# A change to a kernel

A Trainium2 kernel in raw Bass. Each change is traced through the code before it is run; then its result is given, and at the end why.

## The inputs

From the reference program:

~~~python
D_MODEL = 1024
BATCH = 1
SEQ = 512
DEPTH = 2
GRID_W = 64
CTX_LEN = 256
HEAD_DIM = 64
ROPE_THETA = 10000.0
Q_BLOCK = 128
MLA_HEADS = 8
MLA_Q_RANK = 256
MLA_KV_RANK = 128
MLA_NOPE = 64
MLA_ROPE = 32
MLA_V = 64
SWA_HEADS = 8
SWA_KV_HEADS = 2
SWA_GROUP = SWA_HEADS // SWA_KV_HEADS
WINDOW = 128
DIFF_HEADS = D_MODEL // (2 * HEAD_DIM)
D_FF = 2816
ALPHA = (2 * DEPTH) ** 0.25
BETA = (8 * DEPTH) ** -0.25
LN_EPS = 1e-5
RMS_EPS = 1e-6
NEG_INF = -1e30
N_EVEN = (DEPTH + 1) // 2
N_ODD = DEPTH // 2
EVEN_Q_SIZES = (MLA_Q_RANK, SWA_HEADS * HEAD_DIM)
EVEN_KV_SIZES = (MLA_KV_RANK, MLA_ROPE, SWA_KV_HEADS * HEAD_DIM, SWA_KV_HEADS * HEAD_DIM)
EVEN_Q_COLS = sum(EVEN_Q_SIZES)
EVEN_IN = EVEN_Q_COLS + sum(EVEN_KV_SIZES)
EVEN_OUT = MLA_HEADS * MLA_V + SWA_HEADS * HEAD_DIM
DIFF_QK_COLS = DIFF_HEADS * 2 * HEAD_DIM
ODD_IN = 3 * DIFF_QK_COLS
ODD_OUT = DIFF_HEADS * 2 * HEAD_DIM
DEPTH_2 = 1
SSM_WIDTH = D_MODEL // 2
SSM_GROUP = 16
SSM_STATE = 64
DT_MIN = 1e-3
def setup_inputs(seed=0):
    out = dict(first_inputs(seed))
    for name, value in second_inputs(seed + 1).items():
        if name != "x":
            out[name + "_2"] = value
    return out
def setup_inputs(seed=0):
    import zlib
    import numpy as np
    out = dict(_drawn_inputs(seed))
    spreads = {}
    factors = {'b_mod': 7.227,
     'ln1_g': 2.992,
     'ln1_b': 2.835,
     'ln2_g': 3.077,
     'ffn_conv_b': 8.0,
     'mla_q_norm': 8.0,
     'mla_w_qb': 5.814,
     'mla_kv_norm': 8.0,
     'swa_sink': 31.842,
     'diff_lam_q1': 8.0,
     'diff_lam_k1': 5.751,
     'diff_lam_q2': 38.0,
     'diff_lam_k2': 64.0,
     'diff_subln_g': 64.0,
     'mix_norm_g_2': 2.919,
     'ssm_lam_re_2': 200.0,
     'q_norm_g_2': 29.467,
     'k_norm_g_2': 30.691,
     'cmp_pe_2': 12.269,
     'ffn_norm_g_2': 13.573,
     'ln2_b': 4.091,
     'ssm_lam_im_2': 42.776,
     'ssm_b_re_2': 57.928,
     'ssm_b_im_2': 57.464,
     'ssm_c_re_2': 57.408,
     'ssm_c_im_2': 57.296,
     'ssm_log_dt_2': 44.368}
    for name, (base, spread) in spreads.items():
        noise = np.random.default_rng([zlib.crc32(name.encode()), seed]).standard_normal(out[name].shape)
        drawn = base * np.exp(spread * noise) if base else spread * noise
        out[name] = jnp.asarray(drawn.astype(out[name].dtype))
    for name, factor in factors.items():
        out[name] = (out[name] * factor).astype(out[name].dtype)
    return out
~~~

## The kernel

This version passes the check below. Parts that the changes do not touch are left out, as marked.

~~~python
import math
from contextlib import ExitStack
import numpy as np
import concourse.bass as bass
from concourse import mybir
F32 = mybir.dt.float32
F32R = mybir.dt.float32r
I32 = mybir.dt.int32
ALU = mybir.AluOpType
ACT = mybir.ActivationFunctionType
AX_X = mybir.AxisListType.X
P = 128
D = 1024
KD = D // P
S, L = 512, 256
T = S + L
D_FF = 2816
MF = D_FF // P
GRID_W = 64
HD = 64
MLA_H, NOPE, ROPE = 8, 64, 32
# ... lines 22 to 34 left out
CHUNK = 1024
W_RING = 4
R_RING = 3
HALF = 12
PLAIN = ("mod", "w_qb", "w_kvb", "cmp1", "cmp2")
PS_RING = 4
ALL = ((0, S, 0), (S, L, 1))
LAT = ((0, S, 0),)
TWO_PI = 2 * math.pi
def halves():
    return ((0, range(HALF)), (1, range(HALF, MF)))
def ff_chunks(f):
    w = []
    for half, ms in halves():
# ... lines 49 to 67 stand in the diff
def plan_weights():
# ... lines 69 to 75 stand in the diff
    w += [("cmp1", which, k) for which in range(2) for k in range(4)] + [("cmp2",)]
# ... lines 77 to 80 left out
def chunk_floats(key):
# ... lines 82 to 85 left out
    return {"w_qb": 768, "cmp2": 384}.get(key[0], CHUNK)
PARAMS = [("c", 16), ("b_mod", 96), ("ln1_g", 16), ("ln1_b", 16), ("ln2_g", 16), ("ln2_b", 16),
          ("conv_w", 2 * 3 * MF), ("conv_b", 2 * MF), ("q_norm", 2), ("kv_norm", 1), ("sink", 8),
# ... lines 89 to 96 stand in the diff
        out[name] = (at, n)
# ... lines 98 to 101 left out
def build(nc, io, known):
    wplan = plan_weights()
# ... lines 104 to 106 left out
    with ExitStack() as ctx:
        def sb(name, shape, dt=F32):
            return ctx.enter_context(nc.sbuf_tensor(name, shape, dt))
# ... lines 110 to 117 left out
        W = sb("W", [P, W_RING, CHUNK])
        WS = sb("WS", [P, R_RING, 2, CHUNK], F32R)
        C = sb("C", [P, C_N])
        PR = sb("PR", [P, P_N])
# ... lines 122 to 127 stand in the diff
        def const(name, rows=slice(0, P)):
            a, n = C_AT[name]
            return C[rows, a:a + n]
        def par(name, lo=0, n=None, rows=slice(0, P)):
            a, m = P_AT[name]
            return PR[rows, a + lo:a + lo + (m - lo if n is None else n)]
        def sem(name):
            return ctx.enter_context(nc.semaphore(name))
# ... lines 136 to 141 left out
        angles = sem("angles")
# ... lines 143 to 148 stand in the diff
        cmp_exped = sem("cmp_exped")
# ... lines 150 to 172 left out
        pool_step = sem("pool_step")
# ... lines 174 to 179 left out
        shared_key_spread = sem("shared_key_spread")
        condition_ready = sem("condition_ready")
# ... lines 182 to 188 left out
        psum_filled = [sem(f"psum_filled{i}") for i in range(PS_RING)]
        psum_drained = [sem(f"psum_drained{i}") for i in range(PS_RING)]
        weights_landed = [sem(f"weights_landed{i}") for i in range(W_RING)]
        steps = {"act_step": 0, "dve_step": 0, "pool_step": 0, "rounded": 0, "split": 0}
        given = {}
        def one(name, key=None):
            given[name] = given.get(name, 0) + 1
            known[name, key] = given[name]
            return 1
        def value(name, key=None):
            return known.get((name, key), 1)
        def take(key):
            known["job", key] = given["jobs"] = given.get("jobs", -1) + 1
        def slot(key):
            return known.get(("job", key), 0) % PS_RING
        def turn(key):
            return known.get(("job", key), 0) // PS_RING + 1
        def w_slot(*key):
            return w_index[key] % W_RING
        def w_turn(*key):
            return 16 * (w_index[key] // W_RING + 1)
        def w_last_job(key, *chunk):
            known["chunk", w_index[chunk]] = ("job", key)
        def last_use(*chunk):
            c = w_index[chunk]
            known["chunk", c] = ("used", c)
# ... lines 215 to 221 stand in the diff
        def parts_due(so_far, chunk):
            at = -1 if chunk is None else w_index[chunk]
            end = sum(k in s_index for k in wplan[:at + 1]) + R_RING
# ... lines 225 to 244 left out
        SQ = part(Y, 7 * T, 3, T)
        RST = part(Y, 10 * T, 2, T)
# ... lines 247 to 255 left out
        VM = part(Y, 16 * T, 6, 512)
# ... lines 257 to 268 left out
        RD = part(Y, 0, 2, S)
        SQD = part(Y, 2 * S, 2, S)
# ... lines 271 to 291 left out
        HID = part(Y, 15872, 2, P)
# ... lines 293 to 308 left out
        MXT = part(H32, 8192 + 2048, 2, S)
# ... lines 310 to 323 left out
        MLA_UNITS = [("mla", h, i) for h in range(MLA_H) for i in range(6)]
# ... lines 325 to 327 left out
                     + [("kva",), ("kr",), ("ks", 0), ("ks", 1), ("vs",)])
# ... lines 329 to 335 stand in the diff
                return [(j, None) for j in range(6)]
            near = {i - 1: "before", i: None, i + 1: "after"}
# ... lines 338 to 347 left out
        def _(sp):
# ... lines 349 to 353 left out
            for c, key in enumerate(wplan):
                if c == W_RING:
                    sp.dma_start(C[:], io["consts"]).then_inc(consts_landed, 16)
                if c >= W_RING:
                    before = wplan[c - W_RING]
                    if before in s_index:
                        sp.wait_ge(weights_split, s_index[before] + 1)
# ... lines 361 to 363 left out
                sp.dma_start(W[:, c % W_RING, 0:n], io["weights"][c][:, 0:n])\
                    .then_inc(weights_landed[c % W_RING], 16)
            sp.wait_ge(psum_drained[slot(("down", 2, 1, KD - 1))], turn(("down", 2, 1, KD - 1)))
# ... lines 367 to 369 left out
        def _(pe):
            def mm(out, lhsT, rhs, first, last):
                return pe.matmul(out, lhsT, rhs, start=first, stop=last)
# ... lines 373 to 417 left out
                w_last_job(key, *chunk)
# ... lines 419 to 437 stand in the diff
                for key, chunk in jobs:
# ... lines 439 to 453 left out
            def mean(key, name, tiles, rngs, ready=None):
                def rhs(k, lo, n):
                    return tiles(k)[:, lo:lo + n]
                take(key)
                if turn(key) > 1:
                    pe.wait_ge(psum_drained[slot(key)], turn(key) - 1)
                ps = PS[slot(key)]
                K = ready[1]
                for k in range(K):
                    ready[0](k)
                    for lo, n, _ in rngs:
                        ins = mm(ps[:, lo:lo + n], const(name), rhs(k, lo, n), k == 0, k == K - 1)
                ins.then_inc(psum_filled[slot(key)], 1)
# ... lines 467 to 474 left out
            def rotate(key, src, name="rot64", rows=slice(0, P)):
# ... lines 476 to 479 left out
                mm(ps[rows, 0:S], const(name, rows), src, True, True).then_inc(psum_filled[slot((key, "rot"))], 1)
            def attention(units, score, values, dv, also=None):
                def scores(u):
                    for t in range(2 if u[0] == "diff" else 1):
                        take((u, "scores", t))
                        if turn((u, "scores", t)) > 1:
                            pe.wait_ge(psum_drained[slot((u, "scores", t))], turn((u, "scores", t)) - 1)
                        ps = PS[slot((u, "scores", t))]
                        for c, j, n in score_runs(u):
                            q, k = score(u, t, j, n)
                            ins = mm(ps[:, c * P:(c + n) * P], q, k, True, True)
                        ins.then_inc(psum_filled[slot((u, "scores", t))], 1)
                def transposes(u, i):
                    pe.wait_ge(rows_normalised, value("rows_normalised", u))
                    take((u, "turned"))
                    if turn((u, "turned")) > 1:
                        pe.wait_ge(psum_drained[slot((u, "turned"))], turn((u, "turned")) - 1)
                    ps = PS[slot((u, "turned"))]
                    pbuf = rows_of(u, i)
                    for c in range(len(key_tiles(u))):
                        ins = pe.transpose(ps[:, c * P:(c + 1) * P], pbuf[:, c * P:(c + 1) * P],
                                           const("ident"))
                    ins.then_inc(psum_filled[slot((u, "turned"))], 1)
                def output(u, i):
                    pe.wait_ge(psum_drained[slot((u, "turned"))], turn((u, "turned")))
                    take((u, "out"))
                    if turn((u, "out")) > 1:
                        pe.wait_ge(psum_drained[slot((u, "out"))], turn((u, "out")) - 1)
                    ps = PS[slot((u, "out"))]
                    pt = turned_of(u, i)
                    tiles = key_tiles(u)
                    base = 0 if dv == P else HD * (u[1] % 2)
                    for c, (j, _) in enumerate(tiles):
                        ins = mm(ps[base:base + dv, 0:P], values(u, j), pt[:, c * P:(c + 1) * P],
                                 c == 0, c == len(tiles) - 1)
                    ins.then_inc(psum_filled[slot((u, "out"))], 1)
                for i in range(len(units) + 2):
                    if i < len(units):
                        scores(units[i])
                    if i >= 2:
                        output(units[i - 2], i - 2)
                    if 1 <= i <= len(units):
                        transposes(units[i - 1], i - 1)
                    if also and i < len(units):
                        also(i)
            def feed_forward(f, rngs):
                n = T if rngs is ALL else S
                for half, ms in halves():
                    for m in ms:
# ... lines 529 to 532 left out
                        if m > 1:
# ... lines 534 to 540 stand in the diff
                        take(key)
                        if turn(key) > 1:
                            pe.wait_ge(psum_drained[slot(key)], turn(key) - 1)
                        for c in range(2):
# ... lines 545 to 556 left out
                                ins.then_inc(weights_used, last_use(*chunk))
# ... lines 558 to 563 stand in the diff
            pe.wait_ge(consts_landed, 16)
            first_tiles([(key, ("even_in", n)) for n, key in enumerate(EVEN_JOBS[:3])], "even", HT2, ALL)
            modulation(0, EARLY)
            for n in range(3, 11):
# ... lines 568 to 573 left out
                if last[0] in ("qs", "ks", "kr"):
# ... lines 575 to 577 left out
                    else:
# ... lines 579 to 588 stand in the diff
            for g in range(KV_H):
# ... lines 590 to 602 left out
            for k in range(2):
                pe.wait_ge(weights_landed[w_slot("w_qb", k)], w_turn("w_qb", k))
# ... lines 605 to 611 left out
            pe.wait_ge(weights_landed[w_slot("w_kvb")], w_turn("w_kvb"))
# ... lines 613 to 623 left out
            def mla_score(u, t, j, n):
# ... lines 625 to 627 left out
            pe.wait_ge(shared_key_spread, value("shared_key_spread"))
            for h in range(MLA_H):
# ... lines 630 to 636 stand in the diff
                tile(("mix0", m), ("mix0", m), HT2, ALL)
            layer_norm("ln1_0", ("mix0",), ALL)
            feed_forward(0, ALL)
            layer_norm("ln2_0", ("down", 0, 1), ALL)
# ... lines 641 to 677 left out
            def diff_score(u, t, j, n):
                _, h, i = u
                r = slice(HD * t, HD * t + HD)
                return QD[r, h, i * P:(i + 1) * P], KDf[r, h, j * P:(j + n) * P]
# ... lines 682 to 688 stand in the diff
            layer_norm("ln1_1", ("mix1",), LAT)
            feed_forward(1, LAT)
            layer_norm("ln2_1", ("down", 1, 1), LAT)
            rms("mix_norm", LAT)
# ... lines 693 to 760 left out
            for which in range(2):
# ... lines 762 to 764 left out
                for g in range(2):
                    pe.wait_ge(psum_drained[slot((("kc", "vc")[which], g))], turn((("kc", "vc")[which], g)))
                take(("hidden", which))
                if turn(("hidden", which)) > 1:
                    pe.wait_ge(psum_drained[slot(("hidden", which))], turn(("hidden", which)) - 1)
                ps = PS[slot(("hidden", which))]
                for j in range(16):
                    if j % 4 == 0:
                        chunk = ("cmp1", which, j // 4)
                        pe.wait_ge(weights_landed[w_slot(*chunk)], w_turn(*chunk))
# ... lines 775 to 880 left out
        def _(act):
            def link(ins):
                n = steps["act_step"] = steps["act_step"] + 1
                ins.then_inc(act_step, 1)
                act.wait_ge(act_step, n)
            def copy_out(key, dst, rows=slice(0, P), lo=0, n=T, scale=1.0, func=ACT.Copy):
# ... lines 887 to 896 stand in the diff
                    act.wait_ge(weights_landed[c % W_RING], 16 * (c // W_RING + 1))
                    if n >= R_RING:
                        released(act, w_index[splits[n - R_RING]])
                    f = chunk_floats(splits[n])
                    act.activation(WS[:, n % R_RING, 0, 0:f], W[:, c % W_RING, 0:f], ACT.Copy)\
                        .then_inc(weights_rounded, 1)
                    steps["rounded"] = n + 1
            def round_input(key, k, src, dst):
                act.wait_ge(input_made, value("input_made", (key, k)))
                act.activation(dst, src, ACT.Copy).then_inc(input_rounded, one("input_rounded", (key, k)))
            def layer_norm(key, n, then=None):
                for k in range(KD):
                    if k == KD - 1:
                        act.wait_ge(psum_drained[slot((key, "mean"))], turn((key, "mean")))
# ... lines 911 to 915 left out
                layer = int(key[-1])
                for k in range(KD):
                    act.wait_ge(normed, value("normed", (key, k)))
                    act.activation(X[:, k, 0:n], X[:, k, 0:n], ACT.Identity,
                                          bias=par(g, 8 * layer + k, 1)).then_inc(biased, one("biased", (key, k)))
# ... lines 921 to 924 left out
            def rms(key, source):
# ... lines 926 to 928 left out
                root((key, "var"), R[:, 0:S], S, 1)
# ... lines 930 to 937 stand in the diff
                        for t in range(2 if u[0] == "diff" else 1):
                            act.wait_ge(psum_filled[slot((u, "scores", t))], turn((u, "scores", t)))
                            ps = PS[slot((u, "scores", t))]
                            act.wait_ge(row_max, value("row_max", (u, t)))
                            at = 8 * (i % 2) + t
                            if u[0] == "swa":
                                act.activation(stat[:, at + 4:at + 5], par("sink", u[1], 1), ACT.Exp,
                                               bias=stat[:, at:at + 1])
                            dst = P1[:, 2 * (i % 2) + t, 0:n] if u[0] == "diff" else rows_of(u, i)[:, 0:n]
                            act.activation(dst, ps[:, 0:n], ACT.Exp, bias=stat[:, at:at + 1],
                                                      accum_out=stat[:, at + 2:at + 3]).then_inc(psum_drained[slot((u, "scores", t))], 1)
                    if i >= 1:
                        u = units[i - 1]
                        n = len(key_tiles(u)) * P
                        if i >= 3:
                            act.wait_ge(psum_filled[slot((units[i - 3], "out"))], turn((units[i - 3], "out")))
                        copy_out((u, "turned"), turned_of(u, i - 1)[:, 0:n], n=n)
            def feed_forward(f, n):
                for half, ms in halves():
# ... lines 957 to 960 left out
                    for m in ms:
# ... lines 962 to 966 left out
                        if f < 2:
                            act.activation(gc, ps[:, 0:n], ACT.Identity,
                                           scale=par("conv_w", f * 66 + 22 + m, 1),
                                           bias=par("conv_b", f * 22 + m, 1)).then_inc(gate_begun, one("gate_begun", (f, m)))
# ... lines 971 to 975 left out
                        if f < 2:
                            act.wait_ge(psum_drained[slot(("gate", f, m))], turn(("gate", f, m)))
# ... lines 978 to 984 stand in the diff
                            act.activation(SM[:, 11, :], SM[:, 9, :], ACT.Sin, scale=0.5).then_inc(sines, one("sines"))
# ... lines 986 to 988 left out
                    round_activation(ms[-1])
# ... lines 990 to 995 stand in the diff
            for k in range(KD):
# ... lines 997 to 1000 left out
            for n, key in enumerate(EVEN_JOBS):
                what, m = key[0], key[-1]
                if what == "qa":
                    act.wait_ge(psum_filled[slot(key)], turn(key))
                    act.activation(SQ[:, m, :], PS[slot(key)][:, 0:T], ACT.Square).then_inc(low_rank_squared, one("low_rank_squared", m))
# ... lines 1006 to 1008 left out
                elif what == "kva":
                    act.wait_ge(psum_filled[slot(key)], turn(key))
                    act.activation(SQ[:, 2, :], PS[slot(key)][:, 0:T], ACT.Square).then_inc(low_rank_squared, one("low_rank_squared", 2))
# ... lines 1012 to 1019 left out
                    more_weights(("even_in", n))
# ... lines 1021 to 1029 stand in the diff
            for h in range(MLA_H):
                copy_out(("km", h), KM[0:HD, h, :], slice(0, HD))
# ... lines 1032 to 1038 stand in the diff
            feed_forward(0, T)
            layer_norm("ln2_0", T, "diff")
            for m in range(DIFF_H):
                copy_out(("dq", m), QD[:, m, :], n=S, scale=HD ** -0.5)
# ... lines 1043 to 1059 left out
            for h in range(DIFF_H + 2):
                if h < DIFF_H:
# ... lines 1062 to 1064 left out
                    act.activation(SQD[:, h % 2, :], OD[:, h, :], ACT.Square).then_inc(head_squared, one("head_squared", h))
# ... lines 1066 to 1072 stand in the diff
                more_weights(("mix1", m))
# ... lines 1074 to 1128 left out
            for m in range(2):
                src = ps[:, S * m:S * m + 32].rearrange("p (g c) -> p g c", g=2)
                for g in range(2):
                    dst = HID[:, m, 64 * g:64 * g + 64].rearrange("p (h c) -> p h c", c=16)
# ... lines 1133 to 1189 left out
            rms("ffn_norm", lambda k: act.wait_ge(psum_drained[slot(("mix2", k))], turn(("mix2", k))))
# ... lines 1191 to 1213 stand in the diff
            for ri in range(2):
# ... lines 1215 to 1230 left out
        def _(dve):
            def link(ins):
                n = steps["dve_step"] = steps["dve_step"] + 1
                ins.then_inc(dve_step, 1)
                dve.wait_ge(dve_step, n)
# ... lines 1236 to 1246 stand in the diff
                    dve.wait_ge(weights_rounded, n + 1)
                    c, f = w_index[splits[n]], chunk_floats(splits[n])
                    tt(WS[:, n % R_RING, 1, 0:f], W[:, c % W_RING, 0:f],
                       WS[:, n % R_RING, 0, 0:f].bitcast(F32), ALU.subtract).then_inc(weights_split, 1)
                    steps["split"] = n + 1
# ... lines 1252 to 1266 left out
            def rope(key, dst, rows=slice(0, P), tab="64", tmp=None):
# ... lines 1268 to 1274 left out
                tt(dst, dst, tmp[rows], ALU.add).then_inc(rope_done, one("rope_done", key))
                dve.wait_ge(rope_done, value("rope_done", key))
            def residual(key, scaled, rngs, gate, chunks):
# ... lines 1278 to 1283 stand in the diff
                    if key[0] == "down" and key[2] == 1:
                        dve.wait_ge(psum_drained[slot(("down", key[1], 0, m))], turn(("down", key[1], 0, m)))
                    ps = PS[slot(key + (m,))]
                    for lo, n, s in rngs:
                        if gate is None:
                            ins = tt(X[:, m, lo:lo + n], X[:, m, lo:lo + n], ps[:, lo:lo + n], ALU.add)
                        else:
                            ins = stt(X[:, m, lo:lo + n], ps[:, lo:lo + n], gate(m, s), X[:, m, lo:lo + n],
# ... lines 1292 to 1297 stand in the diff
                dve.wait_ge(psum_filled[slot((key, "mean"))], turn((key, "mean")))
                ps = PS[slot((key, "mean"))]
                for k in range(KD):
                    ins = tt(X[:, k, 0:n], X[:, k, 0:n], ps[:, 0:n], ALU.subtract)
                    if k == KD - 1:
                        ins.then_inc(psum_drained[slot((key, "mean"))], 1)
# ... lines 1304 to 1307 left out
                for k in range(KD + 2):
# ... lines 1309 to 1311 left out
                    if after and 1 <= k <= KD:
                        next_layer, half, name = after
# ... lines 1314 to 1329 left out
            def attention(units, dst, also=None):
# ... lines 1331 to 1382 left out
            def feed_forward(f, rngs):
                n = T if rngs is ALL else S
                gate = None if f == 2 else lambda m, s: MOD[:, f, 40 + m, s:s + 1]
                for half, ms in halves():
# ... lines 1387 to 1391 left out
                    for m in ms:
# ... lines 1393 to 1415 left out
                        ps = PS[slot(("up", f, m))]
# ... lines 1417 to 1425 stand in the diff
                    residual(("down", f, half), ("down", f) if f < 2 and half == 0 else None, rngs, gate,
                             lambda m: [("down", f, half, m, c) for c in range(2)])
# ... lines 1428 to 1463 left out
            def state_space(m):
# ... lines 1465 to 1475 left out
                elif m == 4:
# ... lines 1477 to 1482 left out
                    ts(s_(9), s_(9), 3.1415925, -3.1415925, ALU.min, ALU.max).then_inc(angles, one("angles"))
# ... lines 1484 to 1544 left out
            for n in range(11):
# ... lines 1546 to 1557 left out
                if n == 8:
                    dve.wait_ge(psum_drained[slot(("qa_ms",))], turn(("qa_ms",)))
# ... lines 1560 to 1563 left out
                if n == 9:
                    dve.wait_ge(psum_drained[slot(("kva_ms",))], turn(("kva_ms",)))
                    link(dve.reciprocal(RST[:, 1, :], RST[:, 1, :]))
                    stt(KVA, KVA, par("kv_norm"), RST[:, 1, :], ALU.mult, ALU.mult).then_inc(low_rank_normed, one("low_rank_normed", 1))
            def even_out(u):
# ... lines 1569 to 1571 left out
            def later_modulation(i):
                for n in mod0_at_unit(i):
                    modulation(0, n)
            attention(SWA_UNITS, even_out, later_modulation)
# ... lines 1576 to 1582 stand in the diff
            layer_norm("ln2_0", T, (1, 0, "diff"))
# ... lines 1584 to 1597 left out
            for h in range(DIFF_H + 1):
                if h < DIFF_H:
                    dve.wait_ge(psum_drained[slot(("head_ms", h))], turn(("head_ms", h)))
# ... lines 1601 to 1613 left out
            def in2(key):
# ... lines 1615 to 1620 left out
                elif what in ("kc", "vc"):
                    which = {"kc": 0, "vc": 1}[what]
# ... lines 1623 to 1692 left out
            stt(KC, KC, par("kn", 0, 1), KCS[:, 32:64], ALU.mult, ALU.mult).then_inc(kcmp_normed, one("kcmp_normed"))
# ... lines 1694 to 1715 left out
            tt(rows_, rows_, mx.unsqueeze(2).broadcast_to((P, 32, 16)), ALU.subtract).then_inc(cmp_shifted, one("cmp_shifted"))
# ... lines 1717 to 1723 left out
            tt(rows_, rows_, mx.unsqueeze(2).broadcast_to((P, 32, 16)), ALU.mult).then_inc(cmp_weights, one("cmp_weights"))
            for n in range(len(NSA_UNITS) + 2):
                if n < len(NSA_UNITS):
# ... lines 1727 to 1729 left out
                    dve.wait_ge(psum_filled[slot((u, "scores", 0))], turn((u, "scores", 0)))
# ... lines 1731 to 1737 stand in the diff
                                             ps[:].rearrange("p (b c) -> p b c", b=2)[:, :, 0:w],
# ... lines 1739 to 1771 left out
            for m in range(KD):
                total = MXT[:, m % 2, :]
# ... lines 1774 to 1780 left out
                tt(total, MG[:, 0, :], ps[:, 0:S], ALU.mult).then_inc(psum_drained[slot(("glu", m, 0))], 1)
# ... lines 1782 to 1805 left out
def pack_weights(i):
    def cols(w, at, n=P):
        return tiles(w[:, at:at + n])
    def one(key):
# ... lines 1810 to 1839 left out
        if what == "down":
            f, half, m, c = key[1:]
            w = i["ffn_w_down"][f] if f < 2 else i["ffn_w_down_2"][0]
            first = (half * HALF + 8 * c) * P
# ... lines 1844 to 1870 left out
    for n, key in enumerate(plan):
# ... lines 1872 to 1909 left out
def constants():
# ... lines 1911 to 1930 left out
    c["rot32"][64:96] = perm
# ... lines 1932 to 1943 stand in the diff
    import numpy as _np
# ... lines 1945 to 1950 left out
    early = tiles(i["w_mod"][0][:, 0:P * EARLY]).reshape(P, KD, EARLY, P).transpose(0, 2, 1, 3)
# ... lines 1952 to 1965 left out
~~~

## The check

Each version is built for the chip and then run in the instruction-level simulator with its race detector on. The run must end, and the outputs must be finite and agree with the reference within bounds. A version can fail by a data race, a semaphore race, a deadlock, NaN or inf, wrong values, a read of memory that it has not written, or a refusal by the build. The simulator fills memory that was never written with NaN and refuses most reads of bytes that still belong to an earlier tile.

## Change 1, to the kernel above

~~~diff
--- before.py
+++ after.py
@@ -49,19 +49,31 @@
         for m in ms:
             w += [("gate", f, m), ("up", f, m)]
             if f == 0:
-                w += [("mod", 1, n) for n in mod1_chunks(m)]
-        w += [("down", f, half, m, c) for m in range(KD) for c in range(2)]
+                w += [("mod", 1, n) for n in mod1_chunks(half, m)]
+        for m in range(KD):
+            w += [("down", f, half, m, c) for c in range(2)]
+            if f == 0:
+                w += [("mod", 1, n) for n in mod1_chunks(half, m, True)]
     return w
-def mod1_chunks(m):
-    return range(48 * max(0, m - 1) // (MF - 1), 48 * m // (MF - 1))
+def mod1_chunks(half, m, down=False):
+    if down:
+        step = HALF - 1 + m if half == 0 else None
+    else:
+        step = m - 1 if half == 0 else m - 1 + KD
+    steps_ = MF - 1 + KD
+    return range(0) if step is None or step < 0 else range(48 * step // steps_, 48 * (step + 1) // steps_)
 IN2 = ([("u", m) for m in range(4)] + [("cb", m) for m in range(4)]
        + [(w, m) for m in range(4) for w in ("cc", "cx")] + [("q2", m) for m in range(4)]
        + [(w, g) for w in ("kc", "vc", "ksel", "kwin") for g in range(KV_H)]
        + [("vg", c) for c in range(3)])
 EARLY = 2 * KD
+SUMMED = EARLY + 9
 def mod0_at_unit(i):
-    first = EARLY + 9
-    return [first + i // 2] if i % 2 == 0 and first + i // 2 < 48 else []
+    return [SUMMED + i // 3] if i % 3 == 0 and SUMMED + i // 3 < 40 else []
+def mod0_at_mla_unit(i):
+    return [40 + i // 6] if i % 6 == 0 else []
+def mod_streams(layer, n):
+    return 1 if layer == 1 and n >= 16 else 2
 def keys_at_state_tile(i):
     rest = IN2[4:-3]
     return rest[len(rest) * i // SSM_T:len(rest) * (i + 1) // SSM_T]
@@ -69,7 +81,8 @@
     w = [("even_in", 0), ("even_in", 1)]
     for n in range(2, 11):
         w += [("even_in", n), ("mod", 0, EARLY + n - 2)]
-    w += [("mod", 0, n) for n in range(EARLY + 9, 48)] + [("w_qb", 0), ("w_qb", 1), ("w_kvb",)]
+    w += [("mod", 0, n) for n in range(SUMMED, 40)] + [("w_qb", 0), ("w_qb", 1), ("w_kvb",)]
+    w += [("mod", 0, n) for n in range(40, 48)]
     w += [("mix0", m) for m in range(KD)] + ff_chunks(0)
     w += [("diff_in", n) for n in range(24)] + [("mix1", m) for m in range(KD)] + ff_chunks(1)
     w += [("in2",) + key for key in IN2]
@@ -89,8 +102,8 @@
           ("lam", 4 * HD), ("subln", 1), ("mix_g", 8), ("ffn_g", 8), ("lam_re", 16), ("lam_im", 16),
           ("log_dt", 16), ("ssm_d", 4), ("conv2", 12), ("qn", 1), ("kn", 3), ("pe", 32)]
 CONSTS = [("ident", 128), ("rot64", 128), ("rot32", 32), ("cos64", S), ("sin64", S),
-          ("before", 128), ("after", 128), ("causal", 128), ("cmp_mask", 64),
-          ("head_rows", 8), ("m1024", 128), ("m256", 128), ("m128", 128), ("m64", 128)]
+          ("before", 128), ("after", 128), ("ones", 1), ("cmp_mask", 64),
+          ("head_rows", 8), ("m1024", 128), ("m64", 128)]
 def columns(table):
     at, out = 0, {}
     for name, n in table:
@@ -122,6 +135,8 @@
         MOD = sb("MOD", [P, 2, 48, 2])
         silu_c = sb("silu_c", [P, KD, 2])
         stat = sb("stat", [P, 128])
+        MSUM = sb("MSUM", [P, 2, P])
+        MPROD = sb("MPROD", [P, 4, P])
         DECAY = sb("DECAY", [P, SSM_T])
         eps = sb("eps", [P, 2])
         PS = [ctx.enter_context(nc.psum_tensor(f"PS{i}", [P, 1024], F32)) for i in range(PS_RING)]
@@ -143,6 +158,7 @@
         b_bar = sem("b_bar")
         branches_split = sem("branches_split")
         biased = sem("biased")
+        mod_summed = sem("mod_summed")
         rope32_landed = sem("rope32_landed")
         early_landed = [sem(f"early_landed{i}") for i in range(4)]
         centred = sem("centred")
@@ -215,7 +231,9 @@
             return one("weights_used", c)
         def released(eng, c):
             how = known.get(("chunk", c), ("used", 0))
-            if how[0] == "job":
+            if wplan[c][0] == "mod" and wplan[c][1:] >= (0, SUMMED):
+                eng.wait_ge(mod_summed, value("mod_summed", wplan[c]))
+            elif how[0] == "job":
                 eng.wait_ge(psum_filled[slot(how[1])], turn(how[1]))
             else:
                 eng.wait_ge(weights_used, value("weights_used", how[1]))
@@ -329,7 +347,7 @@
         def key_tiles(u):
             kind, h, i = u
             if kind == "nsa":
-                return [(j, "causal" if j == i else None) for j in range(i + 1)]
+                return [(j, "after" if j == i else None) for j in range(i + 1)]
             if i >= 4:
                 return [(4, None), (5, None)]
             if kind in ("mla", "diff"):
@@ -419,19 +437,26 @@
             def modulation(layer, m):
                 chunk = ("mod", layer, m)
                 early = layer == 0 and m < EARLY
+                direct = layer == 0 and m < SUMMED
                 if early:
                     pe.wait_ge(early_landed[m // 4], 16)
                     w = Y[:, CHUNK * m:CHUNK * (m + 1)].rearrange("p (k c) -> p k c", c=P)
-                else:
+                elif direct:
                     pe.wait_ge(weights_landed[w_slot(*chunk)], w_turn(*chunk))
                     w = W[:, w_slot(*chunk), :].rearrange("p (k c) -> p k c", c=P)
+                else:
+                    pe.wait_ge(mod_summed, value("mod_summed", chunk))
                 take(chunk)
                 if turn(chunk) > 1:
                     pe.wait_ge(psum_drained[slot(chunk)], turn(chunk) - 1)
-                for k in range(KD):
-                    ins = mm(PS[slot(chunk)][:, 0:2], w[:, k, :], silu_c[:, k, :], k == 0, k == KD - 1)
+                if direct:
+                    for k in range(KD):
+                        ins = mm(PS[slot(chunk)][:, 0:2], w[:, k, :], silu_c[:, k, :], k == 0, k == KD - 1)
+                else:
+                    for s in range(mod_streams(layer, m)):
+                        ins = mm(PS[slot(chunk)][:, s:s + 1], MSUM[:, s, :], const("ones"), True, True)
                 ins.then_inc(psum_filled[slot(chunk)], 1)
-                if not early:
+                if direct and not early:
                     w_last_job(chunk, *chunk)
             def first_tiles(jobs, name, src, rngs):
                 ws = []
@@ -534,7 +559,7 @@
                             tile(("gate", f, m), ("gate", f, m), h_parts(n), rngs)
                         tile(("up", f, m), ("up", f, m), h_parts(n), rngs)
                         if f == 0:
-                            for c in mod1_chunks(m):
+                            for c in mod1_chunks(half, m):
                                 modulation(1, c)
                     for m in range(KD):
                         key = ("down", f, half, m)
@@ -558,6 +583,9 @@
                             else:
                                 ins.then_inc(psum_filled[slot(key)], 1)
                                 w_last_job(key, *chunk)
+                        if f == 0:
+                            for c in mod1_chunks(half, m, True):
+                                modulation(1, c)
             pe.wait_ge(condition_ready, value("condition_ready"))
             for n in range(EARLY):
                 modulation(0, n)
@@ -579,10 +607,10 @@
                         rotate(last, (QS if last[0] == "qs" else KS)[:, last[1], 0:S])
                 if n == 7:
                     pe.wait_ge(low_rank_squared, value("low_rank_squared", 1))
-                    mean(("qa_ms",), "m256", lambda k: SQ[:, k, :], ALL, (lambda k: None, 2))
+                    mean(("qa_ms",), "m1024", lambda k: SQ[:, k, :], ALL, (lambda k: None, 2))
                 if n == 8:
                     pe.wait_ge(low_rank_squared, value("low_rank_squared", 2))
-                    mean(("kva_ms",), "m128", lambda k: SQ[:, 2, :], ALL, (lambda k: None, 1))
+                    mean(("kva_ms",), "m1024", lambda k: SQ[:, 2, :], ALL, (lambda k: None, 1))
             pe.wait_ge(psum_drained[slot(("vs",))], turn(("vs",)))
             for m in range(4):
                 pe.wait_ge(rope_done, value("rope_done", ("qs", m)))
@@ -630,7 +658,11 @@
                 pe.wait_ge(psum_drained[slot(("km", h))], turn(("km", h)))
             for t in range(6):
                 pe.wait_ge(psum_drained[slot(("vm", t))], turn(("vm", t)))
-            attention(MLA_UNITS, mla_score, lambda u, j: VM[:, j, u[1] * HD:(u[1] + 1) * HD], HD)
+            def last_modulation(i):
+                for n in mod0_at_mla_unit(i):
+                    modulation(0, n)
+            attention(MLA_UNITS, mla_score, lambda u, j: VM[:, j, u[1] * HD:(u[1] + 1) * HD], HD,
+                      last_modulation)
             for u in MLA_UNITS[-4:]:
                 pe.wait_ge(psum_drained[slot((u, "out"))], turn((u, "out")))
             for m in range(KD):
@@ -682,7 +714,7 @@
             attention(DIFF_UNITS, diff_score, lambda u, j: VD[:, j, u[1] * P:(u[1] + 1) * P], P)
             for h in range(DIFF_H):
                 pe.wait_ge(head_squared, value("head_squared", h))
-                mean(("head_ms", h), "m128", lambda k: SQD[:, h % 2, :], LAT, (lambda k: None, 1))
+                mean(("head_ms", h), "m1024", lambda k: SQD[:, h % 2, :], LAT, (lambda k: None, 1))
             pe.wait_ge(head_normed, value("head_normed", DIFF_H - 1))
             for m in range(KD):
                 tile(("mix1", m), ("mix1", m), HS2, LAT)
@@ -887,10 +919,11 @@
                 act.wait_ge(psum_filled[slot(key)], turn(key))
                 ps = PS[slot(key)]
                 act.activation(dst, ps[rows, lo:lo + n], func, scale=scale).then_inc(psum_drained[slot(key)], 1)
-            def root(key, dst, n, which):
+            def root(key, dst, n, which, scale=1.0):
                 act.wait_ge(psum_filled[slot(key)], turn(key))
                 ps = PS[slot(key)]
-                act.activation(dst, ps[:, 0:n], ACT.Sqrt, bias=eps[:, which:which + 1]).then_inc(psum_drained[slot(key)], 1)
+                act.activation(dst, ps[:, 0:n], ACT.Sqrt, bias=eps[:, which:which + 1],
+                               scale=scale).then_inc(psum_drained[slot(key)], 1)
             def more_weights(chunk):
                 for n in parts_due(steps["rounded"], chunk):
                     c = w_index[splits[n]]
@@ -930,8 +963,10 @@
                 then = {"mix_norm": "mix", "ffn_norm": 2}[key]
                 for k in range(KD):
                     round_input(then, k, HTMP[:, k % 3, 0:S], HS2[:, 0, k, :])
-            def attention(units):
+            def attention(units, also=None):
                 for i in range(len(units) + 1):
+                    if also:
+                        also(i)
                     if i < len(units):
                         u = units[i]
                         n = len(key_tiles(u)) * P
@@ -978,7 +1013,7 @@
                             act.activation(gc, gc, ACT.Silu).then_inc(gate_ready, one("gate_ready", (f, m)))
                         more_weights(("up", f, m))
                         if f == 0 and m:
-                            more_weights(("mod", 1, mod1_chunks(m)[-1]))
+                            more_weights(("mod", 1, mod1_chunks(half, m)[-1]))
                         if f == 1 and m == 5:
                             act.wait_ge(angles, value("angles"))
                             act.activation(SM[:, 10, :], SM[:, 9, :], ACT.Sin)
@@ -990,6 +1025,8 @@
                     for m in range(KD):
                         for c in range(2):
                             more_weights(("down", f, half, m, c))
+                        if f == 0 and half == 0:
+                            more_weights(("mod", 1, mod1_chunks(half, m, True)[-1]))
             act.wait_ge(params_landed, 16)
             act.activation(silu_c[:].rearrange("p a b -> p (a b)"), par("c"), ACT.Silu).then_inc(condition_ready, one("condition_ready"))
             act.wait_ge(constants_set, value("constants_set"))
@@ -1021,9 +1058,9 @@
                 if 2 <= n < 10:
                     more_weights(("mod", 0, EARLY + n - 2))
                 if n == 7:
-                    root(("qa_ms",), RST[:, 0, :], T, 1)
+                    root(("qa_ms",), RST[:, 0, :], T, 1, 4.0)
                 if n == 8:
-                    root(("kva_ms",), RST[:, 1, :], T, 1)
+                    root(("kva_ms",), RST[:, 1, :], T, 1, 8.0)
             attention(SWA_UNITS)
             for h in range(MLA_H):
                 copy_out(("qm", h), QM[0:MLA_D, h, :], slice(0, MLA_D), scale=MLA_D ** -0.5)
@@ -1032,7 +1069,7 @@
             for m in range(6):
                 copy_out(("vm", m), VM[:, m, :], n=512)
             more_weights(("w_kvb",))
-            attention(MLA_UNITS)
+            attention(MLA_UNITS, lambda i: more_weights(("mod", 0, 47)) if i == 46 else None)
             for m in range(KD):
                 more_weights(("mix0", m))
             layer_norm("ln1_0", T, 0)
@@ -1066,7 +1103,7 @@
                 if 1 <= h <= DIFF_H:
                     if h >= 3:
                         act.wait_ge(input_made, value("input_made", ("head", h - 3)))
-                    root(("head_ms", h - 1), RD[:, (h - 1) % 2, :], S, 1)
+                    root(("head_ms", h - 1), RD[:, (h - 1) % 2, :], S, 1, 8.0)
                 if h >= 2:
                     round_input("head", h - 2, OD[:, h - 2, :], HS2[:, 0, h - 2, :])
             for m in range(KD):
@@ -1191,23 +1228,54 @@
             feed_forward(2, S)
         @block.gpsimd
         def _(pool):
+            def link(ins):
+                n = steps["pool_step"] = steps["pool_step"] + 1
+                ins.then_inc(pool_step, 1)
+                pool.wait_ge(pool_step, n)
             def scale_residual(layer_key, k_key, n):
                 pool.wait_ge(input_ready, value("input_ready", (layer_key, KD - 1)))
                 for k in range(KD):
                     ins = pool.tensor_scalar(X[:, k, 0:n], X[:, k, 0:n], ALPHA, None, ALU.mult)
                 ins.then_inc(residual_scaled, one("residual_scaled", k_key))
                 pool.wait_ge(residual_scaled, value("residual_scaled", k_key))
-            def link(ins):
-                n = steps["pool_step"] = steps["pool_step"] + 1
-                ins.then_inc(pool_step, 1)
-                pool.wait_ge(pool_step, n)
             pool.memset(eps[:, 0:1], LN_EPS)
             pool.memset(eps[:, 1:2], RMS_EPS).then_inc(constants_set, one("constants_set"))
+            def mod_products(layer, n):
+                key = ("mod", layer, n)
+                pool.wait_ge(weights_landed[w_slot(*key)], w_turn(*key))
+                w = W[:, w_slot(*key), :].rearrange("p (k c) -> p k c", c=P)
+                for s in range(mod_streams(layer, n)):
+                    total = MSUM[:, s, :]
+                    for h in range(2):
+                        c = silu_c[:, 4 * h:4 * h + 4, s:s + 1].broadcast_to((P, 4, P))
+                        link(pool.tensor_tensor(MPROD[:], w[:, 4 * h:4 * h + 4, :], c, ALU.mult))
+                        link(pool.tensor_tensor(MPROD[:, 0:2], MPROD[:, 0:2], MPROD[:, 2:4], ALU.add))
+                        if h == 0:
+                            if s == 0 and (layer, n) != (0, SUMMED):
+                                before = ("mod", layer, n - 1) if n else ("mod", 0, 47)
+                                pool.wait_ge(psum_filled[slot(before)], turn(before))
+                            link(pool.tensor_tensor(total, MPROD[:, 0], MPROD[:, 1], ALU.add))
+                        else:
+                            link(pool.tensor_tensor(MPROD[:, 0], MPROD[:, 0], MPROD[:, 1], ALU.add))
+                            ins = pool.tensor_tensor(total, total, MPROD[:, 0], ALU.add)
+                            if s + 1 < mod_streams(layer, n):
+                                link(ins)
+                ins.then_inc(mod_summed, one("mod_summed", key))
+                pool.wait_ge(mod_summed, value("mod_summed", key))
+            pool.wait_ge(condition_ready, value("condition_ready"))
             scale_residual("even", "mix0", T)
+            for n in range(SUMMED, 40):
+                mod_products(0, n)
             pool.wait_ge(rope_done, value("rope_done", ("kr",)))
             pool.wait_ge(psum_filled[slot(("qm", 0))], turn(("qm", 0)))
             pool.tensor_copy(KM[64:96, :, :], KR[64:96, :].unsqueeze(1).broadcast_to((32, MLA_H, T))).then_inc(shared_key_spread, one("shared_key_spread"))
-            scale_residual(0, ("down", 0), T)
+            pool.wait_ge(shared_key_spread, value("shared_key_spread"))
+            for n in range(40, 48):
+                mod_products(0, n)
+            for n in range(48):
+                if n == 8:
+                    scale_residual(0, ("down", 0), T)
+                mod_products(1, n)
             scale_residual("diff", "mix1", T)
             scale_residual(1, ("down", 1), S)
             pool.wait_ge(phasor_parts, value("phasor_parts"))
@@ -1236,11 +1304,12 @@
             tt, ts, stt = dve.tensor_tensor, dve.tensor_scalar, dve.scalar_tensor_tensor
             def modulation(layer, n):
                 dve.wait_ge(psum_filled[slot(("mod", layer, n))], turn(("mod", layer, n)))
-                ts(MOD[:, layer, n, :], PS[slot(("mod", layer, n))][:, 0:2], par("b_mod", 48 * layer + n, 1),
+                ns = mod_streams(layer, n)
+                ts(MOD[:, layer, n, 0:ns], PS[slot(("mod", layer, n))][:, 0:ns], par("b_mod", 48 * layer + n, 1),
                    None, ALU.add).then_inc(psum_drained[slot(("mod", layer, n))], 1)
                 if n in (15, 39):
                     dve.wait_ge(psum_drained[slot(("mod", layer, n))], turn(("mod", layer, n)))
-                    sc = MOD[:, layer, n - 7:n + 1, :]
+                    sc = MOD[:, layer, n - 7:n + 1, 0:ns]
                     link(ts(sc, sc, 1.0, None, ALU.add))
             def more_weights(chunk):
                 for n in parts_due(steps["split"], chunk):
@@ -1278,6 +1347,7 @@
                 if scaled is not None:
                     dve.wait_ge(residual_scaled, value("residual_scaled", scaled))
                 for m in range(KD):
+                    mods = mod1_chunks(0, m, True) if key == ("down", 0, 0) else range(0)
                     if len(chunks(m)) == 2:
                         more_weights(chunks(m)[0])
                     dve.wait_ge(psum_filled[slot(key + (m,))], turn(key + (m,)))
@@ -1292,6 +1362,9 @@
                                       ALU.mult, ALU.add)
                     ins.then_inc(psum_drained[slot(key + (m,))], 1)
                     more_weights(chunks(m)[-1])
+                    for n in mods:
+                        modulation(1, n)
+                        more_weights(("mod", 1, n))
             def layer_norm(key, n, after):
                 layer, g = int(key[-1]), key[:3] + "_g"
                 dve.wait_ge(psum_drained[slot(({"ln1": ("mix%d" % layer,), "ln2": ("down", layer, 1)}[key[:3]]) + (KD - 1,))], turn(({"ln1": ("mix%d" % layer,), "ln2": ("down", layer, 1)}[key[:3]]) + (KD - 1,)))
@@ -1417,9 +1490,9 @@
                         tt(gc[:, 0:n], gc[:, 0:n], ps[:, 0:n], ALU.mult).then_inc(psum_drained[slot(("up", f, m))], 1)
                         more_weights(("up", f, m))
                         if f == 0 and m:
-                            for c in mod1_chunks(m):
+                            for c in mod1_chunks(half, m):
                                 modulation(1, c)
-                            more_weights(("mod", 1, mod1_chunks(m)[-1]))
+                            more_weights(("mod", 1, mod1_chunks(half, m)[-1]))
                         if f == 1:
                             state_space(m)
                     activation_rest(ms[-1])
@@ -1576,7 +1649,12 @@
             for h in range(MLA_H):
                 rope(("qm", h), QM[mid, h, 0:S], mid, "32")
             more_weights(("w_kvb",))
-            attention(MLA_UNITS, even_out)
+            def last_modulation(i):
+                for n in mod0_at_mla_unit(i):
+                    modulation(0, n)
+                    if n == 47:
+                        more_weights(("mod", 0, n))
+            attention(MLA_UNITS, even_out, last_modulation)
             residual(("mix0",), "mix0", ALL, lambda m, s: MOD[:, 0, 16 + m, s:s + 1], lambda m: [("mix0", m)])
             layer_norm("ln1_0", T, (0, 1, 0))
             feed_forward(0, ALL)
@@ -1731,7 +1809,7 @@
                     ps = PS[slot((u, "scores", 0))]
                     for b in range(2):
                         diag = ps[:, b * S + i * P:b * S + w]
-                        ins = tt(diag, diag, const("causal"), ALU.add)
+                        ins = tt(diag, diag, const("after"), ALU.add)
                     link(ins)
                     at = 8 * (n % 2)
                     dve.tensor_reduce(stat[:, at:at + 2],
@@ -1932,12 +2010,11 @@
     q, k = np.arange(P)[:, None], np.arange(P)[None, :]
     c["before"] = np.where(k >= q, 0, NEG)
     c["after"] = np.where(k <= q, 0, NEG)
-    c["causal"] = c["after"]
+    c["ones"] = np.ones((P, 1))
     end = (np.arange(N_CMP) + 1) * CMP_BLOCK - 1
     c["cmp_mask"] = np.concatenate([np.where(end[None, :] <= i * P + q, 0, NEG) for i in range(4)], 1)
     c["head_rows"] = (np.arange(P)[:, None] // 16 == np.arange(8)[None, :]) * 1.0
-    for n in (1024, 256, 128):
-        c[f"m{n}"] = np.full((P, P), 1.0 / n)
+    c["m1024"] = np.full((P, P), 1.0 / 1024)
     c["m64"] = np.kron(np.eye(2), np.full((64, 64), 1.0 / 64))
     return np.concatenate([c[n] for n, _ in CONSTS], 1).astype(np.float32), rope32.reshape(P, -1)
 def kernel(**inputs):
~~~

### Trace

1. The diff, in order.
   - `mod1_chunks` and `ff_chunks`: layer-1 modulation chunks spread over 29 steps, including `down` half 0.
   - `SUMMED = 25`, `mod0_at_unit`, `mod0_at_mla_unit`: mod 0 chunks 25..39 go to SWA units, 40..47 to MLA units. `mod_streams` gives 1 or 2 columns.
   - `plan_weights`: chunks 40..47 move behind `w_kvb`, directly before `("mix0", 0)`.
   - `CONSTS`: `ones` in, `causal`, `m256`, `m128` out.
   - New SBUF `MSUM`, `MPROD`; new semaphore `mod_summed`; `released` gets a mod branch.
   - `key_tiles`: `causal` becomes `after`.
   - PE: `modulation` multiplies `MSUM` by `ones`; new calls in `down` and in MLA attention; means use `m1024`.
   - ACT: `root` scale, attention `also`, `more_weights` calls, one of them at MLA `i == 46`.
   - Pool: `mod_products`, `link` moved up, new waits.
   - DVE: `modulation` over `ns` columns, calls in `residual`, and `last_modulation` in MLA attention.
   - Constants follow the table.

2. Is every layer-1 chunk covered once? Half 0, m=1 gives step 0: `range(0, 1)`. m=11 gives step 10; down m=0 gives step 11: `range(18, 19)`; down m=7 is step 18; half 1, m=12 is step 19, and m=21 is step 28: `range(46, 48)`. m=0 is step -1, empty. Since 48/29 exceeds 1, no step is empty, so the `[-1]` indexing is safe. Plan, PE and DVE use the same order.

3. Layer 0: `mod0_at_unit` at i=0 gives 25, and at i=42 gives 39; i=45 gives 40, refused by `< 40`. With 48 MLA units, `mod0_at_mla_unit` gives 40 at i=0, 45 at i=30, 47 at i=42. All chunks are covered.

4. Numbers: `m1024` over 256 features times scale 4.0 equals 1/256; over 128 times 8.0 equals 1/128. The activation computes func(scale*in+bias), so eps stays unscaled. `causal` was assigned from `after`, so the values agree.

5. Is the new modulation product right? Pool multiplies `w[:, k, c]` by `silu_c[:, k, s]` and sums eight k into `MSUM[:, s, :]`: pairs by `MPROD[:, 0:2] + MPROD[:, 2:4]`, then the two halves. PE then contracts the partitions against `ones`. Both matmuls write different columns and are complete single-instruction groups, so a second `start` clearing bits destroys no partial sum. Pool touches only SBUF, and `silu_c` is awaited by `condition_ready`.

6. Can Pool overwrite `MSUM` while PE reads it? The first write to `total` for a chunk follows `pool.wait_ge(psum_filled[slot(before)], turn(before))`, and `before` increments on its last matmul. PE matmuls complete in order, so both columns are consumed. `MPROD` steps are linked by `pool_step`, and the final add is awaited through `mod_summed`. The weight slot is released on `mod_summed`, after the last read of `w`. These close.

7. Does Pool's order block? `scale_residual(0, ...)` comes at layer-1 n=8. The eight products before it need PE only to reach `modulation(1, 6)`, in `gate`/`up`. The scaled residual is first needed at `down`, step 11. No cycle there.

8. Layer-1 chunks 16 and up write only `MOD[:, 1, n, 0:1]`. The printed users of these chunks run with `LAT`, stream 0, so stream 1 is unneeded there.

9. Next, `more_weights` around MLA. DVE's new callback does, at i=42:
   `modulation(0, n)` and then `if n == 47: more_weights(("mod", 0, n))`.
   ACT does the matching rounding only at `if i == 46`, at the top of its iteration 46. Each DVE part begins with `dve.wait_ge(weights_rounded, n + 1)`, and ACT increments `weights_rounded`. Question: can ACT reach iteration 46 while DVE waits inside the callback for chunk 47?

10. PE's job order around it, all printed: iteration 42 takes scores(42) = job J, out(40) = J+1, turned(41) = J+2, mod 47 = J+3. Iteration 43 has no modulation: scores(43) = J+4, out(41) = J+5, turned(42) = J+6. Iteration 44 starts with scores(44) = J+7. With `PS_RING = 4`, J+7 shares the slot of J+3 and is one turn later. So `pe.wait_ge(psum_drained[slot((u, "scores", t))], turn(...) - 1)` makes scores(44) wait for the drain of mod 47.

11. That drain is DVE's `modulation(0, 47)`. DVE therefore cannot have reduced unit 44 before it, wherever the left-out lines call `also`. Directly after the modulation DVE enters `more_weights(("mod", 0, 47))`. If that waits, `row_max` for unit 44 is not produced; the row maximum is DVE's, as its NSA code shows with `dve.tensor_reduce(stat...)`, though the MLA reduction line is left out.

12. ACT in iteration 44 waits `act.wait_ge(row_max, value("row_max", (u, t)))` for unit 44, two iterations before `also(46)`. So the cycle is: DVE waits for `weights_rounded`, ACT for `row_max` of unit 44, and that lies behind DVE's wait.

13. Does the DVE call really have parts to do? Lines 225 onward of `parts_due` are left out. `end` for mod 47 is the split chunks so far plus `R_RING`: the 11 `even_in` (mod, `w_qb` and `w_kvb` are in `PLAIN`) plus 3 = 14, naming `mix0` 0, 1 and 2. They are the next three chunks in the plan, at distances 1 to 3, inside the four-slot ring. A call that returned nothing here would need a rule that lets no part run ahead, against the `+ R_RING`.

14. Could ACT have rounded them earlier, at its `more_weights(("w_kvb",))` before MLA attention? The `end` for `w_kvb` is also 14, so this rests on the hidden limit. If it returned `mix0` parts there, ACT would wait for `mix0` 0 to land. Its slot belongs to the chunk four earlier, mod (0, 44), freed by `mod_summed`. Pool sums 44 only after `psum_filled` of mod 43, which PE does at MLA unit 18, behind ACT's exponentials. ACT would then hang before the loop. So a rounding before unit 42 is impossible; it only moves the stop earlier.

15. Are the `mix0` weights available at i=42? `mix0` 2 needs mod 46 summed, which needs mod 45 from PE at i=30, so they can land. The block is purely ACT's late placement against DVE's earlier wait.

16. Weighing: arithmetic, coverage, `MSUM` reuse and slot release close. The remaining fault does not depend on timing: DVE waits for a rounding that ACT issues only after DVE has served units 44 and 45. The one uncertainty is the unseen end of `parts_due`. The forecast is that the kernel stops during MLA attention, with DVE on `weights_rounded`, ACT on `row_max` and PE soon behind them.

Verdict before the run: it deadlocks (chance of passing: 8 in 100).

### Result

The version deadlocked.

~~~text
DeadlockException: Deadlock detected!
simulate(): machine quiescent with 21 timeline(s) still parked — deadlock:
  core 0 I-158: parked on SemWait { wait: SyncWait { sync_type: semaphore, id: 105, ant_name: Some("weights_split"), wait_mode: sem_ge_imm, wait_value: Some(12), wait_reg: None }, receive_overhead_ns: 0 }
  core 0 I-16799: parked on SemWait { wait: SyncWait { sync_type: semaphore, id: 146, ant_name: Some("row_max"), wait_mode: sem_ge_imm, wait_value: Some(92), wait_reg: None }, receive_overhead_ns: 8 }
  core 0 I-20057: parked on SemWait { wait: SyncWait { sync_type: semaphore, id: 167, ant_name: Some("weights_landed2"), wait_mode: sem_ge_imm, wait_value: Some(240), wait_reg: None }, receive_overhead_ns: 35 }
  core 0 I-22717: parked on SemWait { wait: SyncWait { sync_type: semaphore, id: 104, ant_name: Some("weights_rounded"), wait_mode: sem_ge_imm, wait_value: Some(12), wait_reg: None }, receive_overhead_ns: 7 }
[cut]
~~~

## Trying a fix

Steps 9 to 12 found it: DVE I-22717 needs `weights_rounded` 12 (`mix0` 0, split 11), ACT I-16799 needs `row_max` 92, likely unit 43, one before step 11's. SP (`weights_split` 12) and Pool (chunk 58) follow. ACT must round before that wait: at 42, DVE's unit.

~~~diff
--- before.py
+++ after.py
@@ -1070,5 +1070,5 @@
                 copy_out(("vm", m), VM[:, m, :], n=512)
             more_weights(("w_kvb",))
-            attention(MLA_UNITS, lambda i: more_weights(("mod", 0, 47)) if i == 46 else None)
+            attention(MLA_UNITS, lambda i: more_weights(("mod", 0, 47)) if i == 42 else None)
             for m in range(KD):
                 more_weights(("mix0", m))
~~~

At the top of iteration 42 ACT needs only `mix0` 0 to 2 landed. The last reuses the slot of mod 46, whose sum needs mod 45, filled at PE unit 30, so nothing waits on ACT's later work. The `WS` slots belong to long finished `even_in` jobs. DVE then passes `weights_rounded` 12. The risk is a second fault in the new layer-1 schedule in `down`, which the run never reached; its ACT and DVE calls look matched. Chance of passing: 86 in 100.

The patched version passed the check.

The run confirms that ACT's call at 42 cures the deadlock and that the layer-1 schedule in `down` passes; the patched version was not run on a chip. Nothing of the change is lost, but ACT may now wait for `mix0` weights before unit 42's exponentials. "ACT must round before that wait" is too strong: DVE's call could instead move past the maxima that ACT needs. "`mix0` 0 to 2" guesses at the left-out end of `parts_due`, and unit 43 rests on the left-out SWA list and on the left-out lines of DVE's attention loop.

## Why change 1 failed

The rule is that of the unsatisfiable waits which the Trainium skill's page on debugging hangs lists: two engines must not each wait for an increment that the other issues later. Before the change MLA attention carried no weight-staging call: ACT and DVE both made theirs outside it, after `w_kvb` and then for `mix0`. A chip would hang too (not run), since the order stands in the code.

The trace in hindsight. The forecast was right, with the right cause: steps 9 to 11 and 13, decided by step 13's count giving part 11. The result confirms part 11, though not the end of 14, and settles the doubt whether `parts_due` has a part to do; ACT reaching the attention loop also shows that the earlier `w_kvb` call did not block it.

Step 12, "ACT in iteration 44 waits", is likely false: `row_max` 92 is 48 + 44, index 43, if the left-out SWA list has 48 units.

Step 14, "a rounding before unit 42 is impossible", is false: `("mix0", 0)`, plan index 46, needs index 42, mod 44, summed, which follows mod 43 at unit 18. The failing version merely has no ACT call in between; the patched version rounds at the top of iteration 42, before that unit's exponentials, and passes.

Step 16's "units 44 and 45" is true but incomplete: it likely omits 43.

To carry over. When matching calls of two engines are placed in their instruction streams, check that the engine issuing the awaited increment can reach its call without results the other engine produces only after its own wait.
